# A change to a kernel

A Trainium2 kernel in raw Bass. Each change is traced through the code before it is run; then its result is given, and at the end why.

## The inputs

From the reference program:

~~~python
D_MODEL = 1024
BATCH = 1
SEQ = 256
DEPTH = 1
POOL_WIDTH = 512
POOL_WINDOWS = (2, 4, 8, 16)
POOL_GROUPS = len(POOL_WINDOWS)
POOL_GROUP_WIDTH = POOL_WIDTH // POOL_GROUPS
N_HEADS = 8
HEAD_DIM = 64
ATTN_WIDTH = N_HEADS * HEAD_DIM
N_IDX_HEADS = 4
IDX_DIM = 64
IDX_SCALE = (IDX_DIM ** -0.5) * (N_IDX_HEADS ** -0.5)
ATTN_SCALE = HEAD_DIM ** -0.5
TOPK_MAX = 256
Q_BLOCK = 128
REL_BUCKETS = 32
REL_MAX_DIST = 128
N_BRANCHES = 2
N_EXPERTS = 32
TOP_K_EXPERTS = 4
D_FF = D_MODEL
SWIGLU_LIMIT = 7.0
SWIGLU_ALPHA = 1.702
RMS_EPS = 1e-5
NEG_BIG = -1e30
SPLIT_SIZES = (POOL_WIDTH, ATTN_WIDTH, ATTN_WIDTH, ATTN_WIDTH,
               N_IDX_HEADS * IDX_DIM, IDX_DIM, N_IDX_HEADS, N_BRANCHES * D_MODEL)
D_IN = sum(SPLIT_SIZES)
kernel_name = "hybrid_pool_dsa_gated_moe_block"
_drawn_inputs = setup_inputs
def setup_inputs(seed: int = 0) -> dict:
    key = jax.random.key(seed)
    ks = jax.random.split(key, 20)
    f32 = jnp.float32
    nrm = lambda k, shape, sc: jax.random.normal(k, shape, f32) * sc
    return {
        "x": nrm(ks[0], (BATCH, SEQ, D_MODEL), 1.0),
        "mix_norm": 1.0 + nrm(ks[1], (DEPTH, D_MODEL), 0.02),
        "w_in": nrm(ks[2], (DEPTH, D_MODEL, D_IN), D_MODEL ** -0.5),
        "pool_w": nrm(ks[3], (DEPTH, POOL_GROUPS, POOL_GROUP_WIDTH, POOL_GROUP_WIDTH), POOL_GROUP_WIDTH ** -0.5),
        "pool_scale": 1.0 + nrm(ks[4], (DEPTH, POOL_WIDTH), 0.1),
        "w_branch_pool": nrm(ks[5], (DEPTH, POOL_WIDTH, D_MODEL), POOL_WIDTH ** -0.5),
        "w_branch_attn": nrm(ks[6], (DEPTH, ATTN_WIDTH, D_MODEL), ATTN_WIDTH ** -0.5),
        "rel_bias": nrm(ks[7], (REL_BUCKETS, N_HEADS), 0.5),
        "w_out": nrm(ks[8], (DEPTH, D_MODEL, D_MODEL), D_MODEL ** -0.5),
        "ffn_norm": 1.0 + nrm(ks[9], (DEPTH, D_MODEL), 0.02),
        "w_router": nrm(ks[10], (DEPTH, D_MODEL, N_EXPERTS), D_MODEL ** -0.5),
        "b_router": nrm(ks[11], (DEPTH, N_EXPERTS), 0.01),
        "w1": nrm(ks[12], (DEPTH, N_EXPERTS, D_MODEL, 2 * D_FF), D_MODEL ** -0.5),
        "b1": nrm(ks[13], (DEPTH, N_EXPERTS, 2 * D_FF), 0.01),
        "w2": nrm(ks[14], (DEPTH, N_EXPERTS, D_FF, D_MODEL), D_FF ** -0.5),
        "b2": nrm(ks[15], (DEPTH, N_EXPERTS, D_MODEL), 0.01),
        "final_norm": 1.0 + nrm(ks[16], (D_MODEL,), 0.02),
    }
def setup_inputs(seed=0):
    import zlib
    import numpy as np
    out = dict(_drawn_inputs(seed))
    spreads = {}
    factors = {'b1': 8.0, 'b2': 8.0, 'final_norm': 2.854}
    for name, (base, spread) in spreads.items():
        noise = np.random.default_rng([zlib.crc32(name.encode()), seed]).standard_normal(out[name].shape)
        drawn = base * np.exp(spread * noise) if base else spread * noise
        out[name] = __import__('jax').numpy.asarray(drawn.astype(out[name].dtype))
    for name, factor in factors.items():
        out[name] = (out[name] * factor).astype(out[name].dtype)
    return out
~~~

## The kernel

This version passes the check below. Parts that the changes do not touch are left out, as marked.

~~~python
import concourse.bass as bass
from concourse import mybir
from contextlib import ExitStack
import math
import numpy as np
P = 128
SEQ, D = 256, 1024
TB = SEQ // P
KD = D // P
HALF = 512
POOL_WINDOWS = (2, 4, 8, 16)
NH, DH = 8, 64
# ... lines 13 to 15 left out
NE, TOPE = 32, 4
F = D
# ... lines 18 to 20 left out
SLOTS = 64
ROUNDS = SEQ // SLOTS
# ... lines 23 to 26 left out
SLOT = 2048
FRING = 7
PIECE = SLOT // 2
# ... lines 30 to 33 left out
STEPS = 12
CHUNK = 2 * SLOT
# ... lines 36 to 38 left out
GROUP = 4
PAIRS = NE // 2
TURNS = GROUP * CHUNKS // ERING
K_ID, K_TRI, K_ONE, K_IOTA, K_FOLD, K_BAND = 0, 128, 256, 384, 448, 488
N_CONST = K_BAND + 12 * 128
R_MASK, R_COMB, R_COUNT = 5, 9, 11
def hybrid_block(nc, x, mix_cols, w_in, pool_w, pool_scale, w_bp, w_ba, rel_bias, w_out,
                 ffn_norm, ffn_cols, w_router, b_router, w12, b1, b2, final_norm, consts, bucket_hot, out):
# ... lines 47 to 51 left out
    with ctx:
        def sem(name):
            return ctx.enter_context(nc.semaphore(name))
        base = -(-nc.sbuf_base // 64) * 64
        floats = (nc.sbuf_usable_end - base) // 4
        ctx.enter_context(nc.sbuf_tensor("arena", [P, (nc.sbuf_usable_end - nc.sbuf_base) // 4 - 32], f32))
        top = [0]
        def at(name, off, n, dt=f32, parts=P):
            assert off + n <= floats, (name, off + n, floats)
            return nc.alloc_sbuf_tensor_at(name, [parts, n], dt, offset=base + 4 * off)[:, :]
        def new(name, n, dt=f32):
            off = top[0]
            top[0] = off + -(-n // 8) * 8
            return at(name, off, n, dt)
        hs = new("hs", TB * D).rearrange("p (b d) -> p b d", b=TB)
        cst = new("cst", K_BAND)
# ... lines 68 to 75 stand in the diff
        mcol = new("mcol", KD)
        pscale = new("pscale", 4)
        wiT = new("wiT", SEQ)[DI:DI + NIH, :]
        wi = new("wi", TB * NIH).rearrange("p (b i) -> p b i", b=TB)
        stat = new("stat", 64)
        sq, var, std, rstd = stat[:, 0:4], stat[:, 4:6], stat[:, 6:8], stat[:, 8:10]
        lsum, linv, nlmax, warm = stat[:, 10:12], stat[:, 12:14], stat[:, 14:16], stat[:, 16:18]
        hmax, nhmax, hsum, hinv = (stat[:, 20 + 4 * i:24 + 4 * i].rearrange("p (r b) -> p r b", r=2) for i in range(4))
        m8 = stat[:, 40:48]
        o_xs = top[0]
        xs = new("xs", TB * D).rearrange("p (b d) -> p b d", b=TB)
        o1 = top[0]
        r1 = new("r1", 7680)
        qT = r1[:, 0:1024].rearrange("p (b t) -> p b t", b=4)
        kT = r1[:, 1024:2048].rearrange("p (b t) -> p b t", b=4)
        qiT = r1[:, 2048:2560].rearrange("p (b t) -> p b t", b=2)
        kiT = r1[:, 2560:2816]
        relu = r1[:, 2816:3840].rearrange("p (r j s) -> p r j s", r=2, j=2)
        score = r1[:, 3840:4352].rearrange("p (b s) -> p b s", b=2)
        atth = at("atth", o1 + 2048, 1024, f32r).rearrange("p (g t) -> p g t", g=4)
        attl = at("attl", o1 + 3072, 1024, f32r).rearrange("p (g t) -> p g t", g=4)
        vv = r1[:, 4352:5376].rearrange("p (b c) -> p b c", b=2)
        logit = r1[:, 5376:6144].rearrange("p (r s) -> p r s", r=2)
        prob = r1[:, 6144:6912].rearrange("p (r s) -> p r s", r=2)
# ... lines 100 to 115 stand in the diff
        keepm = new("keepm", TB * SEQ).rearrange("p (b s) -> p b s", b=TB)
        poolw = new("poolw", 4 * P).rearrange("p (g d) -> p g d", g=4)
        o3 = top[0]
        r3 = new("r3", 3584)
        uu = r3[:, 0:1024].rearrange("p (b c) -> p b c", b=2)
        pooledT = r3[:, 1024:2048].rearrange("p (g t) -> p g t", g=4)
        band = r3[:, 2048:3584].rearrange("p (m t) -> p m t", t=P)
        mixh = at("mixh", o3, 1024, f32r).rearrange("p (g t) -> p g t", g=4)
        mixl = at("mixl", o3 + 2048, 1024, f32r).rearrange("p (g t) -> p g t", g=4)
        rt = r3[:, 2048:]
        lg = rt[:, 0:80].rearrange("p (b e) -> p b e", b=2)
        lgt = rt[:, 80:160].rearrange("p (b e) -> p b e", b=2)
        top8 = rt[:, 160:176].rearrange("p (b e) -> p b e", b=2)
        rep8 = rt[:, 176:192].rearrange("p (b e) -> p b e", b=2)
        emask = rt[:, 192:256].rearrange("p (b e) -> p b e", b=2)
        eexp = rt[:, 256:320].rearrange("p (b e) -> p b e", b=2)
        comb = rt[:, 320:386].rearrange("p (b e) -> p b e", b=2)
# ... lines 133 to 138 stand in the diff
        o_bias = top[0]
        bias = new("bias", NH * SEQ).rearrange("p (h s) -> p h s", h=NH)
        o_ring = top[0]
        ring = new("ring", FRING * SLOT).rearrange("p (r n) -> p r n", r=FRING)
# ... lines 143 to 148 stand in the diff
        o_hT = top[0]
# ... lines 150 to 155 stand in the diff
        row_dram = nc.dram_tensor("row_dram", (1, NH * SEQ), f32, kind="Internal").ap()
        skew_dram = nc.dram_tensor("skew_dram", (P, NH * SEQ), f32, kind="Internal").ap()
        ring_loaded = [sem(f"ring_loaded{i}") for i in range(FRING)]
        chunk_loaded = [sem(f"chunk_loaded{i}") for i in range(PLACES)]
        chunks_used = sem("chunks_used")
        high_ready, low_ready, piece_used = sem("high_ready"), sem("low_ready"), sem("piece_used")
        x_loaded = [sem(f"x_loaded{b}") for b in range(TB)]
# ... lines 163 to 165 left out
        router_loaded, b1_loaded, b2_loaded = sem("router_loaded"), sem("b1_loaded"), sem("b2_loaded")
# ... lines 167 to 188 left out
        counts_done = sem("counts_done")
        combT_done, combT_ready = sem("combT_done"), sem("combT_ready")
        count_ready = sem("count_ready")
        sel_ready = sem("sel_ready")
        pick_ready, gather_done, xgT_ready = sem("pick_ready"), sem("gather_done"), sem("xgT_ready")
        gpick_ready, gT_done, gT_ready = sem("gpick_ready"), sem("gT_done"), sem("gT_ready")
# ... lines 195 to 201 stand in the diff
        first = [
            (o_masks, END - ERING),
            (o_bias + 3 * CHUNK, END),
            (o_bias, END),
            (o_gates, END),
            (o_bias + CHUNK, END),
# ... lines 208 to 211 left out
            (o_xs, END - ERING),
        ]
        assert len(first) == PLACES and o_masks + SLOT == o3 and o_xs + SLOT == o1 and FRING == 7
        place = [at(f"place{i}", off, CHUNK) for i, (off, _) in enumerate(first)]
# ... lines 216 to 224 left out
        assert len({p[0] for p in slots}) == ERING
        gain_free = 2 * (1 + max(c for c, p in enumerate(plan) if first[p[0]][0] == o_masks))
# ... lines 227 to 234 left out
        def _(sp):
# ... lines 236 to 251 left out
            for w in (w_bp, w_ba, w_out):
                wk = w.rearrange("(k p) n -> p k n", p=P)
                for i in range(wk.shape[1] // 2):
                    load(use, wk[:, 2 * i:2 * i + 2, :], 2, D)
# ... lines 256 to 270 left out
            for c in range(END):
# ... lines 272 to 274 left out
                else:
                    sp.wait_ge(chunks_used, 2 * plan[c][2] + 2)
                chunk(c // CHUNKS, c % CHUNKS, place[plan[c][0]], chunk_loaded[plan[c][0]])
            def load_group(r, g):
                for c in range(GROUP * CHUNKS):
                    i = slots[c % ERING][0]
                    sp.wait_ge(chunks_used, (r * NE + g * GROUP) * STEPS + 2 * (c - ERING + 1))
                    chunk(g * GROUP + c // CHUNKS, c % CHUNKS, place[i], chunk_loaded[i])
            with sp.Fori(1, NE // GROUP) as g:
# ... lines 284 to 286 left out
            with sp.If(most > SLOTS):
                with sp.Fori(1, ROUNDS) as r:
                    with sp.Fori(0, NE // GROUP) as g:
                        load_group(r, g)
            for q in range(4):
                b, half = q // 2, slice(q % 2 * HALF, (q % 2 + 1) * HALF)
                sp.wait_ge(h_ready, 2 * TB + q + 1)
                sp.dma_start(out[b * P:(b + 1) * P, half], hs[:, b, half]).then_inc(out_saved, 16)
            sp.wait_ge(out_saved, 16 * 4)
        @block.gpsimd
        def _(pool):
# ... lines 298 to 304 left out
            pool.dma_start(skew_dram, row_dram.to_broadcast([P, NH * SEQ])).then_inc(skew_saved, 16)
            pool.wait_ge(skew_saved, 16)
            skewed = bass.AP(tensor=skew_dram.tensor, offset=P - 1, ap=[[NH * SEQ - 1, P], [SEQ, NH], [1, SEQ]])
            pool.dma_start(bias, skewed).then_inc(bias_loaded, 16)
            def causal(ready, t, b, fill, done):
                n = P * (b + 1)
                pool.wait_ge(ready, b + 1)
                nc.gpsimd.affine_select(out=t[:, b, 0:n], in_=t[:, b, 0:n], compare_op=ALU.is_ge, fill=fill,
                                        base=P * b, pattern=[[-1, n]], channel_multiplier=1).then_inc(done, 1)
# ... lines 314 to 316 left out
            pool.dma_start(gffn, ffn_norm.partition_broadcast(P)).then_inc(gffn_loaded, 16)
            pool.dma_start(wr, w_router.rearrange("(k p) e -> p k e", p=P)).then_inc(router_loaded, 16)
            pool.dma_start(br, b_router.partition_broadcast(P)).then_inc(router_loaded, 16)
            pool.dma_start(gcol, ffn_cols).then_inc(router_loaded, 16)
            causal(kept_ready, keepm, 1, NEG_BIG, keepm_ready)
            for n, q in enumerate(ORDER):
                half = slice(HALF * (q % 2), HALF * (q % 2 + 1))
                m = hs[:, q // 2, half]
# ... lines 325 to 331 stand in the diff
        @block.scalar
        def _(a):
            a.dma_start(cst, consts[:, 0:K_BAND]).then_inc(cst_loaded, 16)
            a.dma_start(mcol, mix_cols).then_inc(mcol_loaded, 16)
            def squares(i, order):
                for n, q in enumerate(order):
                    b, c = q // 2, q % 2
                    half = slice(c * HALF, (c + 1) * HALF)
# ... lines 340 to 343 left out
                    else:
                        a.wait_ge(scattered, 4 * PAIRS - 3 + n)
                    nc.scalar.activation(hs[:, b, half], YSUM[q][:, :] if i == 2 else xs[:, b, half], ACT.Square,
# ... lines 347 to 349 left out
            def root(i, b):
                a.wait_ge(var_ready, 2 * i + b + 1)
                nc.scalar.activation(std[:, b:b + 1], var[:, b:b + 1], ACT.Sqrt, scale=1.0 / D).then_inc(std_ready, 1)
            def fetch_root_table():
                nc.scalar.activation(warm[:, 0:1], warm[:, 1:2], ACT.Sqrt)
            def high(n):
# ... lines 356 to 359 left out
                nc.scalar.activation(piece_cols(wh[:, n % LOOK, :], n), ring_piece(n), ACT.Copy).then_inc(high_ready, 1)
            def normed_high():
                a.wait_ge(mcol_loaded, 16)
                for k in range(KD):
                    if k % 2 == 0:
                        a.wait_ge(tp_done, k // 2 + 1)
                    ins = nc.scalar.activation(hTh[:, k, :], bank[k // 2][:, (k % 2) * SEQ:(k % 2 + 1) * SEQ], ACT.Copy,
# ... lines 367 to 369 left out
            def merged_high(banks):
                for j in banks:
                    a.wait_ge(tp_done, 4 + j + 1)
                    nc.scalar.activation(hTh[:, 2 * j:2 * j + 2, :],
                                         bank[j][:, :].rearrange("p (k t) -> p k t", k=2), ACT.Copy).then_inc(tp_high, 1)
            def indexer_operands():
                a.wait_ge(piece_used, P_Q)
                for half in (slice(0, DI), slice(DI, 2 * DI)):
                    nc.scalar.activation(kiT[half, :], bank[5][0:DI, 0:SEQ], ACT.Copy).then_inc(idx_ready, 1)
                nc.scalar.activation(wiT, bank[5][DI:DI + NIH, 0:SEQ], ACT.Copy).then_inc(idx_ready, 1)
                nc.scalar.activation(qiT, bank[4][:, :].rearrange("p (b t) -> p b t", b=2), ACT.Copy)\
                    .then_inc(idx_ready, 1)
            def indexer_relu():
                for b in range(TB):
                    n = P * (b + 1)
                    a.wait_ge(sc_done, b + 1)
                    if b == 0:
                        nc.scalar.activation(wi, bank[5][:, 3 * P:3 * P + TB * NIH].rearrange("p (b i) -> p b i", b=TB),
                                             ACT.Copy).then_inc(idx_ready, 1)
# ... lines 389 to 394 left out
            def group_out(g):
                a.wait_ge(piece_used, P_Q + 4 * (g + 1))
                for b in range(2):
                    src = bank[2 * (g % 2) + b][:, :]
                    pair = src.rearrange("p (b t) -> p b t", b=2)
                    if g < 2:
                        nc.scalar.activation((qT if g == 0 else kT)[:, 2 * b:2 * b + 2, :], pair, ACT.Copy)\
                            .then_inc(half_evac, 1)
                    elif g < 4:
                        nc.scalar.activation((vv if g == 2 else uu)[:, b, :], src, ACT.Copy).then_inc(half_evac, 1)
                    else:
                        if g == 4:
                            a.wait_ge(row_saved, 16)
                        nc.scalar.activation(gates[:, (g - 4) // 2, b, HALF * (g % 2):HALF * (g % 2 + 1)], src, ACT.Copy)\
                            .then_inc(half_evac, 1)
            def pooled():
                for i in range(2):
                    a.wait_ge(pool_done, i + 1)
                    nc.scalar.activation(pooledT[:, 2 * i:2 * i + 2, :],
                                         bank[4 + i][:, :].rearrange("p (g t) -> p g t", g=2), ACT.Copy)\
                        .then_inc(pool_evac, 1)
            def mixed_high():
                a.wait_ge(poolw_loaded, 32)
                for g in range(4):
                    a.wait_ge(pool_done, 2 + g // 2 + 1)
                    nc.scalar.activation(mixh[:, g, :], bank[4 + g // 2][:, (g % 2) * SEQ:(g % 2 + 1) * SEQ], ACT.Copy,
                                         scale=pscale[:, g:g + 1]).then_inc(mix_high, 1)
            def exps(h):
# ... lines 423 to 426 left out
                for b, (s0, n) in enumerate(((0, P), (P, SEQ))):
# ... lines 428 to 430 left out
            def probs_transposed(h):
# ... lines 432 to 434 left out
                nc.scalar.activation(pT[:, h % 2, :], bank[4][:, 0:384], ACT.Copy).then_inc(pT_ready, 1)
            def attended_high(pr):
                a.wait_ge(pv_done, 2 * pr + 2)
                nc.scalar.activation(atth[:, pr, :], bank[5][:, 0:SEQ], ACT.Copy).then_inc(att_high, 1)
# ... lines 439 to 441 left out
            for n in range(N_PIECES):
# ... lines 443 to 464 left out
                    if q in (0, 1):
                        probs_transposed(2 * (p - 7) + q)
                    elif q == 2:
                        attended_high(p - 7)
                if n in (39, 41):
                    a.wait_ge(half_evac, 16)
# ... lines 471 to 476 stand in the diff
                a.wait_ge(tp_done, 8 + j + 1)
                nc.scalar.activation(xT[:, 2 * j:2 * j + 2, :],
                                     bank[j][:, :].rearrange("p (k t) -> p k t", k=2), ACT.Copy).then_inc(tp_evac, 1)
            for b in range(TB):
                root(1, b)
            a.wait_ge(parts_done, 1)
            nc.scalar.activation(parts, bank[2][:, 0:SEQ], ACT.Copy).then_inc(parts_ready, 1)
# ... lines 484 to 487 left out
            def copy_xgT(halves, h, buffer):
                a.wait_ge(gather_done, halves)
                nc.scalar.activation(xgT[buffer][:, 4 * h:4 * h + 4, :],
                                     GATHER[:, :].rearrange("p (k s) -> p k s", k=4), ACT.Copy).then_inc(xgT_ready, 1)
            def experts_round(r):
                copy_xgT(r * (2 * PAIRS + 2) + 1, 0, 0)
                if isinstance(r, int):
                    a.wait_ge(combT_done, 1)
                    for half in (slice(0, NE), slice(NE, 2 * NE)):
                        nc.scalar.activation(combT[half, :], bank[3][0:NE, 0:SEQ], ACT.Copy).then_inc(combT_ready, 1)
                copy_xgT(r * (2 * PAIRS + 2) + 2, 1, 0)
                with a.Fori(0, NE // GROUP) as g:
                    for i in range(GROUP):
                        u = r * NE + g * GROUP + i
                        a.wait_ge(gclip_ready, u + 1)
# ... lines 503 to 515 stand in the diff
            with a.If(most > SLOTS):
                with a.Fori(1, ROUNDS) as r:
                    experts_round(r)
                a.wait_ge(scattered, ROUNDS * 4 * PAIRS)
            fetch_root_table()
            squares(2, range(4))
        @block.vector
        def _(v):
            def square_sum(i, b, squares_needed):
                v.wait_ge(squares_ready, 4 * i + squares_needed)
                nc.vector.tensor_scalar(var[:, b:b + 1], sq[:, 2 * b:2 * b + 1], sq[:, 2 * b + 1:2 * b + 2], D * EPS,
# ... lines 527 to 531 left out
            def result(b, c):
                half = slice(c * HALF, (c + 1) * HALF)
                nc.vector.scalar_tensor_tensor(out=hs[:, b, half], in0=YSUM[2 * b + c][:, :], scalar=rstd[:, b:b + 1],
                                               in1=gfin[:, half], op0=ALU.mult, op1=ALU.mult).then_inc(h_ready, 1)
            def low(n):
                v.wait_ge(high_ready, n + 1)
                nc.vector.tensor_tensor(piece_cols(wl[:, n % LOOK, :], n), ring_piece(n),
                                        piece_cols(wh[:, n % LOOK, :], n).bitcast(f32), ALU.subtract)\
                    .then_inc(low_ready, 1)
            def normed_low():
                v.wait_ge(mcol_loaded, 16)
                for k in range(KD):
                    if k % 2 == 0:
                        v.wait_ge(tp_high, k // 2 + 1)
                    ins = nc.vector.scalar_tensor_tensor(out=hTl[:, k, :], in0=bank[k // 2][:, (k % 2) * SEQ:(k % 2 + 1) * SEQ],
                                                         scalar=mcol[:, k:k + 1], in1=hTh[:, k, :].bitcast(f32),
                                                         op0=ALU.mult, op1=ALU.subtract)
                    if k % 2:
                        ins.then_inc(tp_low, 1)
            def merged_low(banks):
                for j in banks:
                    v.wait_ge(tp_high, 4 + j + 1)
                    k = slice(2 * j, 2 * j + 2)
                    nc.vector.tensor_tensor(hTl[:, k, :], bank[j][:, :].rearrange("p (k t) -> p k t", k=2),
                                            hTh[:, k, :].bitcast(f32), ALU.subtract).then_inc(tp_low, 1)
# ... lines 557 to 585 left out
            def mixed_low():
                for g in range(4):
                    v.wait_ge(mix_high, g // 2 * 2 + 2)
                    nc.vector.scalar_tensor_tensor(out=mixl[:, g, :], in0=bank[4 + g // 2][:, (g % 2) * SEQ:(g % 2 + 1) * SEQ],
                                                   scalar=pscale[:, g:g + 1], in1=mixh[:, g, :].bitcast(f32),
                                                   op0=ALU.mult, op1=ALU.subtract).then_inc(mix_low, 1)
            def softmax_in(h):
# ... lines 593 to 606 left out
                for b, (s0, n) in enumerate(((0, P), (P, SEQ))):
# ... lines 608 to 613 left out
            def softmax_out(h):
# ... lines 615 to 618 left out
                for b, (s0, n) in enumerate(((0, P), (P, SEQ))):
# ... lines 620 to 622 left out
            def attended_low(pr):
                v.wait_ge(att_high, pr + 1)
                nc.vector.tensor_tensor(attl[:, pr, :], bank[5][:, 0:SEQ], atth[:, pr, :].bitcast(f32), ALU.subtract)\
                    .then_inc(att_low, 1)
            def gate_quarter(i, n):
                q = ORDER[n] if i else n
                b, half = q // 2, slice(HALF * (q % 2), HALF * (q % 2 + 1))
# ... lines 630 to 634 left out
                g = gates[:, i, b, half]
                nc.vector.tensor_tensor(g if i else hs[:, b, half], bank[4 * i + q][:, :], g, ALU.mult)\
# ... lines 637 to 672 left out
                elif n == 45:
                    merged_low((0, 1))
                    for i in (2, 3):
                        gate_quarter(1, i)
            nc.vector.memset(lg[:, :, NE:], MASKED)
            nc.vector.memset(posn, 0.0)
            nc.vector.memset(comb, 0.0)
# ... lines 680 to 689 stand in the diff
                else:
                    v.wait_ge(piece_used, N_PIECES)
                xh = xs[:, q // 2, HALF * (q % 2):HALF * (q % 2 + 1)]
                nc.vector.tensor_tensor(xh, bank[4 + q][:, :], xh, ALU.add).then_inc(x_ready, 1)
            for j in (0, 1):
                v.wait_ge(tp_done, 8 + j + 1)
                nc.vector.tensor_copy(xT[:, 2 * j:2 * j + 2, :],
# ... lines 697 to 700 left out
            for b in range(TB):
                inverse(1, b)
                nc.vector.scalar_tensor_tensor(out=hs[:, b, :], in0=xs[:, b, :], scalar=rstd[:, b:b + 1],
                                               in1=gffn, op0=ALU.mult, op1=ALU.mult).then_inc(h_ready, 1)
# ... lines 705 to 724 left out
            assert routed[0] == R_MASK
# ... lines 726 to 732 left out
            assert routed[0] == R_COMB
# ... lines 734 to 737 left out
            def make_picks(e):
                for b in range(TB):
                    for i in range(2):
                        ins = nc.vector.tensor_scalar(pick[:, b, i * SLOTS:(i + 1) * SLOTS], iota_r,
                                                      posn[:, b, bass.ds(e + i, 1)], None, ALU.is_equal)
                ins.then_inc(pick_ready, 1)
            def experts_round(r):
                if not isinstance(r, int):
                    v.wait_ge(scattered, r * (4 * PAIRS))
                    nc.vector.tensor_scalar(iota_r, iota_r, float(SLOTS), None, ALU.add).then_inc(iota_ready, 1)
                    v.wait_ge(iota_ready, r + 1)
                make_picks(0)
                if isinstance(r, int):
                    v.wait_ge(counts_done, 1)
                    link(nc.vector.tensor_reduce(cmax, bank[3][0:1, 0:NE], X, ALU.max))
                    assert routed[0] == R_COUNT
                    nc.vector.tensor_copy(count, cmax).then_inc(count_ready, 1)
                with v.Fori(0, NE // GROUP) as g:
                    for i in range(GROUP):
                        e = g * GROUP + i
                        u = r * NE + e
                        if i % 2 == 0:
                            v.wait_ge(gather_done, r * (2 * PAIRS + 2) + e + 2)
                            for b in range(TB):
                                for j in range(2):
                                    ins = nc.vector.tensor_scalar(gpick[:, b, j * SLOTS:(j + 1) * SLOTS], iota_r,
                                                                  posn[:, b, bass.ds(e + j, 1)],
                                                                  comb[:, b, bass.ds(e + j, 1)],
# ... lines 766 to 768 left out
                        v.wait_ge(chunks_used, u * STEPS + KD)
                        nc.vector.tensor_scalar(gclip, GA[:, :], LIMIT, None, ALU.min).then_inc(gclip_ready, 1)
                        nc.vector.tensor_scalar(uclip, UA[:, :], LIMIT, -LIMIT, ALU.min, ALU.max).then_inc(uclip_ready, 1)
                        v.wait_ge(uclip_ready, u + 1)
                        nc.vector.scalar_tensor_tensor(out=uclip, in0=uclip, scalar=1.0, in1=gclip,
                                                       op0=ALU.add, op1=ALU.mult).then_inc(gu_ready, 1)
                        v.wait_ge(sig_ready, u + 1)
# ... lines 776 to 784 stand in the diff
            with v.If(most > SLOTS):
                with v.Fori(1, ROUNDS) as r:
                    experts_round(r)
            v.wait_ge(gfin_loaded, 16)
            square_sum(2, 0, 2)
            inverse(2, 0)
# ... lines 791 to 797 left out
        def _(pe):
            mm = nc.tensor.matmul
# ... lines 800 to 811 left out
            def three(o, ah, al, bh, bl, start, stop, first_in_bank=True):
                mm(o, ah, bh, start=start and first_in_bank, stop=False, skip_group_check=True)
                mm(o, ah, bl, start=False, stop=False, skip_group_check=True)
                return mm(o, al, bh, start=False, stop=stop, skip_group_check=True)
            def piece_idx(n):
                h, l = piece_cols(wh[:, n % LOOK, :], n), piece_cols(wl[:, n % LOOK, :], n)
                for i in range(2):
                    k = 2 * (n - P_IDX) + i
                    for blk, (bk, c0) in enumerate(((bank[4], 0), (bank[4], SEQ), (bank[5], 0))):
                        c = slice(blk * P, (blk + 1) * P)
                        ins = three(bk[:, c0:c0 + SEQ], h[:, i, c], l[:, i, c], hTh[:, k, :], hTl[:, k, :],
                                    k == 0, k == KD - 1, c0 == 0)
                ins.then_inc(piece_used, 1)
            def piece_group(n):
# ... lines 826 to 829 left out
                for i in range(2):
                    k = 2 * kp + i
                    st, sp_ = k == 0, k == KD - 1
                    if g < 2:
                        for blk in range(4):
                            c = slice(blk * P, (blk + 1) * P)
                            ins = three(bank[2 * (g % 2) + blk // 2][:, (blk % 2) * SEQ:(blk % 2 + 1) * SEQ],
                                        h[:, i, c], l[:, i, c], hTh[:, k, :], hTl[:, k, :], st, sp_, blk % 2 == 0)
                    else:
                        for b in range(TB):
                            ins = three(bank[2 * (g % 2) + b][:, :], tok(hTh, k, b), tok(hTl, k, b),
                                        h[:, i, :], l[:, i, :], st, sp_)
                ins.then_inc(piece_used, 1)
            def piece_product(n, n0, nk, ah, al, banks, done, order):
                k = n - n0
                h, l = wh[:, n % LOOK, :], wl[:, n % LOOK, :]
                for i, q in enumerate(order):
# ... lines 847 to 850 left out
                    b, c = q // 2, slice((q % 2) * HALF, (q % 2 + 1) * HALF)
                    ins = three(banks[q][:, :], tok(ah, k, b), tok(al, k, b), h[:, c], l[:, c], k == 0, k == nk - 1)
# ... lines 853 to 855 left out
            def attention_branch():
                for c in range(2):
                    for k in range(4):
# ... lines 859 to 861 left out
                        h, l = wh[:, n % LOOK, c * HALF:(c + 1) * HALF], wl[:, n % LOOK, c * HALF:(c + 1) * HALF]
                        for b in range(TB):
                            ins = three(bank[4 + 2 * b + c][:, :], tok(atth, k, b), tok(attl, k, b), h, l, k == 0, k == 3)
# ... lines 865 to 870 left out
            def indexer_scores():
# ... lines 872 to 875 left out
                for b in range(TB):
                    for i in range(NIH):
                        r, c = DI * (i % 2), SEQ * (i // 2)
                        ins = mm(bank[4 + 2 * b + i % 2][:, c:c + P * (b + 1)], qiT[r:r + DI, i // 2, b * P:(b + 1) * P],
                                 kiT[r:r + DI, 0:P * (b + 1)], start=True, stop=True)
                    ins.then_inc(sc_done, 1)
            def pooling():
# ... lines 883 to 885 left out
                for g in range(4):
                    ug, bk, c = slice(g * P, (g + 1) * P), bank[4 + g // 2], (g % 2) * SEQ
                    mm(bk[:, c:c + P], uu[:, 0, ug], band[:, 3 * g, :], start=True, stop=True)
                    mm(bk[:, c + P:c + SEQ], uu[:, 0, ug], band[:, 3 * g + 1, :], start=True, stop=False)
                    ins = mm(bk[:, c + P:c + SEQ], uu[:, 1, ug], band[:, 3 * g + 2, :], start=False, stop=True)
                    if g % 2:
                        ins.then_inc(pool_done, 1)
            def mixing():
                pe.wait_ge(poolw_loaded, 32)
                for g in range(4):
                    pe.wait_ge(pool_evac, 1 + g // 2)
                    ins = mm(bank[4 + g // 2][:, (g % 2) * SEQ:(g % 2 + 1) * SEQ], poolw[:, g, :], pooledT[:, g, :],
# ... lines 898 to 900 left out
            def logits(p):
# ... lines 902 to 906 left out
                half = (slice(0, DH), slice(DH, 2 * DH))
                for i in range(2):
                    mm(bank[6 + i][:, 0:P], qT[half[i], p, 0:P], kT[half[i], p, 0:P], start=True, stop=True)
                for i in range(2):
                    mm(bank[6 + i][:, P:P + SEQ], qT[half[i], p, P:SEQ], kT[half[i], p, :], start=True, stop=True)\
# ... lines 912 to 921 left out
            def values(p):
                if p >= 1:
                    pe.wait_ge(att_low, p)
                for i in range(2):
                    pe.wait_ge(pT_ready, 2 * p + i + 1)
                    c = slice((2 * p + i) * DH, (2 * p + i + 1) * DH)
                    mm(bank[5][i * DH:(i + 1) * DH, 0:SEQ], vv[:, 0, c], pT[:, i, 0:SEQ], start=True, stop=False)
                for i in range(2):
                    c = slice((2 * p + i) * DH, (2 * p + i + 1) * DH)
                    mm(bank[5][i * DH:(i + 1) * DH, P:SEQ], vv[:, 1, c], pT[:, i, SEQ:SEQ + P], start=False, stop=True)\
# ... lines 932 to 934 left out
            for n in range(N_PIECES):
# ... lines 936 to 962 left out
                if n == 1:
                    pe.wait_ge(table_loaded, 32)
                    mm(bank[6][0:NH, 0:SEQ], table, hot, start=True, stop=True).then_inc(skew_done, 1)
                elif n == 21:
                    pooling()
                elif n == 23:
                    mixing()
                q, p = n % 4, n // 4
                if 24 <= n < 39:
                    if q in (0, 1):
                        transpose_probs(2 * (p - 6) + q)
# ... lines 974 to 983 stand in the diff
            transposes(xs, (0, 1), lambda b, c: (x_ready, 2 * c + b + 1))
            residual(0)
            residual(2)
            pe.wait_ge(wr_ready, 1)
            for k in range(KD):
                if k % 4 == 0:
                    pe.wait_ge(tp_evac, 4)
                o = bank[2][(k % 4) * NE:(k % 4 + 1) * NE, 0:SEQ]
# ... lines 992 to 1004 stand in the diff
            mm(bank[2][:, NE:2 * NE], ones, emask[:, 0, :], start=True, stop=False)
            mm(bank[2][:, NE:2 * NE], tri, emask[:, 1, :], start=False, stop=True).then_inc(rank_done, 1)
            for b in range(TB):
                ins = mm(bank[3][:, 0:NE], ones, emask[:, b, :], start=b == 0, stop=b == 1)
            ins.then_inc(counts_done, 1)
            residual(3)
            def gather(h):
                for k in range(4):
                    d = slice((4 * h + k) * P, (4 * h + k + 1) * P)
                    for b in range(TB):
                        ins = mm(GATHER[:, k * P:(k + 1) * P], hs[:, b, d], pick[:, b, :],
# ... lines 1016 to 1024 left out
            def expert(r, g, i):
                e = g * GROUP + i
                u, u4 = r * NE + e, r * (NE // GROUP) + g
                written_out = isinstance(g, int)
                pair = g * (GROUP // 2) + i // 2
                own = slice((i % 2) * SLOTS, (i % 2 + 1) * SLOTS)
                own_chunk = i * CHUNKS
                for k in range(KD):
                    if i % 2 == 0 and k % 4 == 0:
                        if written_out and i == 0 and k == 4:
                            gather(1)
                        pe.wait_ge(xgT_ready, r * (2 * PAIRS + 2) + 2 * pair + k // 4 + 1)
                    if k % 2 == 0:
                        pair_k = loaded_chunk(u4, own_chunk + k // 2, written_out)
                    w = pair_k[:, (k % 2) * SLOT:(k % 2 + 1) * SLOT]
                    for bk, c in ((GA, 0), (UA, F)):
                        for part, c1 in ((lo, c), (hi, c + HALF)):
                            ins = mm(bk[part, :], xgT[i // 2 % 2][:, k, own], w[:, c1:c1 + HALF],
                                     start=False, stop=k == KD - 1)
                    ins.then_inc(chunks_used, 1)
                if written_out:
# ... lines 1046 to 1048 left out
                    rows = slice((i % 2) * NE, (i % 2 + 1) * NE)
                    mm(YSUM[i][:, :], combT[rows, (i // 2) * P:(i // 2 + 1) * P], b2s[rows, :],
                       start=False, stop=True, skip_group_check=True)
                if i % 2 == 0:
                    pe.wait_ge(gpick_ready, r * PAIRS + pair + 1)
                    for b in range(TB):
                        ins = nc.tensor.transpose(YT[:, b * P:(b + 1) * P], gpick[:, b, :], ident)
                    ins.then_inc(gT_done, 1)
                    pe.wait_ge(pick_ready, r * (PAIRS + 1) + pair + 2)
                else:
                    pe.wait_ge(xgT_ready, r * (2 * PAIRS + 2) + 2 * pair + 3)
                gather(i % 2)
                pe.wait_ge(act_ready, u + 1)
                for c in range(4):
# ... lines 1063 to 1074 stand in the diff
                        rows4 = loaded_chunk(u4, own_chunk + j // 2, written_out).rearrange("p (k n) -> p k n", k=4)
                    w = rows4[:, 2 * (j % 2):2 * (j % 2) + 2, :]
                    for kk in range(2):
                        k = 2 * (j - KD) + kk
                        a_k = actT[:, (k % 4) * P + (k // 4) * SLOTS:(k % 4) * P + (k // 4 + 1) * SLOTS]
# ... lines 1080 to 1093 stand in the diff
            for b in range(TB):
                ins = nc.tensor.transpose(bank[3][0:NE, b * P:(b + 1) * P], comb[:, b, 0:NE], ident)
            ins.then_inc(combT_done, 1)
            for i in range(GROUP):
                expert(0, 0, i)
            with pe.Fori(1, NE // GROUP) as g:
                for i in range(GROUP):
# ... lines 1101 to 1103 left out
            with pe.If(most > SLOTS):
                with pe.Fori(1, ROUNDS) as r:
                    pe.wait_ge(pick_ready, r * (PAIRS + 1) + 1)
                    for h in range(2):
                        pe.wait_ge(xgT_ready, r * (2 * PAIRS + 2) + h)
                        gather(h)
                    with pe.Fori(0, NE // GROUP) as g:
                        for i in range(GROUP):
                            expert(r, g, i)
def constants():
# ... lines 1114 to 1119 left out
    c[:, K_IOTA:K_IOTA + SLOTS] = np.arange(1, SLOTS + 1)
    c[:, K_FOLD:K_FOLD + NE + 1] = s % NE == t[:, 0:NE + 1] % NE
    for g, w in enumerate(POOL_WINDOWS):
# ... lines 1123 to 1126 left out
        for i, m in enumerate(blocks):
            at = K_BAND + (3 * g + i) * P
            c[:, at:at + P] = m
# ... lines 1130 to 1138 left out
def kernel(x, mix_norm, w_in, pool_w, pool_scale, w_branch_pool, w_branch_attn, rel_bias, w_out, ffn_norm,
           w_router, b_router, w1, b1, w2, b2, final_norm):
    import concourse.bacc as bacc
    from concourse.bass_utils import run_bass_kernel_spmd
    arrays = {
        "x": x[0], "mix_cols": mix_norm[0].reshape(KD, P).T, "w_in": w_in[0], "pool_w": pool_w[0],
        "pool_scale": pool_scale[0].reshape(4, P).T, "w_branch_pool": w_branch_pool[0],
        "w_branch_attn": w_branch_attn[0], "rel_bias": rel_bias, "w_out": w_out[0],
        "ffn_norm": ffn_norm[0], "ffn_cols": ffn_norm[0].reshape(KD, P).T,
# ... lines 1148 to 1154 stand in the diff
    arrays = {f"in_{n}": np.ascontiguousarray(a) for n, a in arrays.items()}
    nc = bacc.Bacc("TRN2", target_bir_lowering=False, num_devices=1)
    args = [nc.dram_tensor(n, a.shape, mybir.dt.from_np(a.dtype), kind="ExternalInput").ap() for n, a in arrays.items()]
    out = nc.dram_tensor("out", (SEQ, D), mybir.dt.float32, kind="ExternalOutput").ap()
    hybrid_block(nc, *args, out)
    r = run_bass_kernel_spmd(nc, [arrays], core_ids=[0])
    return r.results[0]["out"].reshape(1, SEQ, D)
~~~

## The check

Each version is built for the chip and then run in the instruction-level simulator with its race detector on. The run must end, and the outputs must be finite and agree with the reference within bounds. A version can fail by a data race, a semaphore race, a deadlock, NaN or inf, wrong values, a read of memory that it has not written, or a refusal by the build. The simulator fills memory that was never written with NaN and refuses most reads of bytes that still belong to an earlier tile. The race detector takes semaphore waits and drains, with what follows from them, as order. Queue order serves between TensorE's matmuls and transposes, except in the row-tile case below; on another engine it does not order a compute instruction's write after an earlier compute instruction's read, whatever the distance. It also counts as data races, when nothing orders them, two engines on one PSUM bank and 32-partition quadrant, reads included; two matmuls from different row tiles of one tiling mode into one bank and quadrant; and two Pool instructions in which different Q7 cores both read or both write the same 16 partitions, the cores being counted from each operand's start partition. A wait on an engine's compute instruction covers its earlier compute instructions. Most reads of SBUF or PSUM bytes last written under another tensor's name are refused, padding included.

## Change 1, to the kernel above

~~~diff
--- before.py
+++ after.py
@@ -68,8 +68,9 @@
         ident, tri = cst[:, K_ID:K_ID + P], cst[:, K_TRI:K_TRI + P]
         ones, iota1 = cst[:, K_ONE:K_ONE + P], cst[:, K_IOTA:K_IOTA + SLOTS]
         fold = cst[:, K_FOLD:K_FOLD + NE + 1]
+        o_gffn = top[0]
         gffn = new("gffn", D)
-        ys = gffn.rearrange("p (c n) -> p c n", c=2)
+        ysh = nc.alloc_sbuf_tensor_at("ysh", [P, D], f32r, offset=base + 4 * o_gffn)[:, :].rearrange("p (c n) -> p c n", c=2)
         wr = new("wr", KD * NE).rearrange("p (k e) -> p k e", k=KD)
         br = new("br", NE)
         gcol = new("gcol", KD)
@@ -100,16 +101,17 @@
         pT = r1[:, 6912:7680].rearrange("p (r s) -> p r s", r=2)
         hot = r1[0:BUCKETS, 6144:6144 + SEQ]
         table = r1[0:BUCKETS, 6400:6400 + NH]
-        b1s = r1[:, 2048:2560]
+        bg = at("bg", o1 + 2048, HALF, f32r)
         b2s = r1[0:2 * NE, 2560:3072]
         xgT = [r1[:, o:o + 1024].rearrange("p (k s) -> p k s", k=KD) for o in (3072, 4352)]
-        gT = r1[:, 4096:4352]
+        gTh = at("gTh", o1 + 4096, SEQ, f32r)
+        gTl = at("gTl", o1 + 7296, SEQ, f32r)
         gclip = r1[:, 5376:5888]
         act = r1[:, 5888:6400]
         actT = r1[:, 6400:6912]
         parts = r1[:, 6400:6656]
         combT = r1[0:2 * NE, 6912:7168]
-        sel = r1[:, 7168:7232]
+        sel = at("sel", o1 + 7552, P, f32r)
         iota_r = r1[:, 7232:7296]
         o_masks = top[0]
         gfin = new("gfin", D)
@@ -133,6 +135,7 @@
         posn = rt[:, 386:454].rearrange("p (b e) -> p b e", b=2)
         cmax = rt[0:1, 454:455]
         uclip = rt[:, 464:976]
+        b1s = rt[:, 464:1488].rearrange("p (i n) -> p i n", i=2)
         pick = rt[:, 976:1232].rearrange("p (b s) -> p b s", b=TB)
         gpick = rt[:, 1232:1488].rearrange("p (b s) -> p b s", b=TB)
         count = at("count", o3 + 2048 + 456, 1, i32, 1)
@@ -143,6 +146,7 @@
         o_gates = top[0]
         gates = new("gates", TB * 2 * D).rearrange("p (i b c) -> p i b c", i=2, b=TB)
         skew = at("skew", o_gates, SEQ)[0:NH, :]
+        ysl = at("ysl", o_gates - SLOT, D, f32r).rearrange("p (c n) -> p c n", c=2)
         o_split = top[0]
         wh = new("wh", LOOK * PIECE, f32r).rearrange("p (i n) -> p i n", i=LOOK)
         wl = new("wl", LOOK * PIECE, f32r).rearrange("p (i n) -> p i n", i=LOOK)
@@ -150,6 +154,7 @@
         hTh = new("hTh", KD * SEQ, f32r).rearrange("p (k t) -> p k t", k=KD)
         hTl = new("hTl", KD * SEQ, f32r).rearrange("p (k t) -> p k t", k=KD)
         xT = at("xT", o_hT, KD * SEQ).rearrange("p (k t) -> p k t", k=KD)
+        bu = new("bu", HALF, f32r)
         bank = [ctx.enter_context(nc.psum_tensor(f"bank{i}", [P, HALF], f32)) for i in range(8)]
         GA, UA, GATHER, YT = bank[0:4]
         YSUM = bank[4:8]
@@ -195,7 +200,9 @@
         gclip_ready, sig_ready, act_ready = sem("gclip_ready"), sem("sig_ready"), sem("act_ready")
         uclip_ready, gu_ready = sem("uclip_ready"), sem("gu_ready")
         actT_done, actT_ready = sem("actT_done"), sem("actT_ready")
-        y_ready, y1_ready, scattered = sem("y_ready"), sem("y1_ready"), sem("scattered")
+        y_high, y_low, scattered = sem("y_high"), sem("y_low"), sem("scattered")
+        gT_low = sem("gT_low")
+        b1_high, b1_split = sem("b1_high"), sem("b1_split")
         iota_ready = sem("iota_ready")
         out_saved = sem("out_saved")
         END = GROUP * CHUNKS
@@ -325,7 +332,7 @@
                 pool.wait_ge(gated, 4 + n + 1)
                 nc.gpsimd.tensor_tensor(m, m, gates[:, 1, q // 2, half], ALU.add).then_inc(merged, 1)
             pool.wait_ge(piece_used, P_WO)
-            pool.dma_start(b1s, b1).then_inc(b1_loaded, 16)
+            pool.dma_start(b1s, b1.rearrange("i p n -> p i n")).then_inc(b1_loaded, 16)
             pool.dma_start(b2s, b2).then_inc(b2_loaded, 16)
             pool.wait_ge(chunks_used, gain_free)
             pool.dma_start(gfin, final_norm.partition_broadcast(P)).then_inc(gfin_loaded, 16)
@@ -471,6 +478,9 @@
                     for b in range(TB):
                         nc.scalar.activation(gates[:, (n - 39) // 2, b, :], gates[:, (n - 39) // 2, b, :], ACT.Sigmoid)\
                             .then_inc(gate_ready, 1)
+            a.wait_ge(b1_loaded, 16)
+            nc.scalar.activation(bg, b1s[:, 0, :], ACT.Copy).then_inc(b1_high, 1)
+            nc.scalar.activation(bu, b1s[:, 1, :], ACT.Copy).then_inc(b1_high, 1)
             fetch_root_table()
             squares(1, ORDER)
             for j in (2, 3):
@@ -503,13 +513,15 @@
                         nc.scalar.activation(act, gclip, ACT.Sigmoid, scale=ALPHA).then_inc(sig_ready, 1)
                         if i % 2 == 0:
                             a.wait_ge(gT_done, r * PAIRS + g * (GROUP // 2) + i // 2 + 1)
-                            nc.scalar.activation(gT, YT[:, 0:SEQ], ACT.Copy).then_inc(gT_ready, 1)
+                            nc.scalar.activation(gTh, YT[:, 0:SEQ], ACT.Copy).then_inc(gT_ready, 1)
                         copy_xgT(r * (2 * PAIRS + 2) + g * GROUP + i + 3, i % 2, (i // 2 + 1) % 2)
                         a.wait_ge(actT_done, u + 1)
                         nc.scalar.activation(actT, GA[:, :], ACT.Copy).then_inc(actT_ready, 1)
                         a.wait_ge(chunks_used, u * STEPS + STEPS)
                         own = slice((i % 2) * SLOTS, (i % 2 + 1) * SLOTS)
-                        nc.scalar.activation(ys[own, 0, :], YT[0:SLOTS, :], ACT.Copy).then_inc(y_ready, 1)
+                        for c in range(2):
+                            nc.scalar.activation(ysh[own, c, :], YT[c * SLOTS:(c + 1) * SLOTS, :], ACT.Copy)\
+                                .then_inc(y_high, 1)
             experts_round(0)
             a.wait_ge(count_ready, 1)
             most = a.value_load(count[0:1, 0:1], min_val=0, max_val=SEQ)
@@ -680,10 +692,19 @@
             nc.vector.memset(rep8, MASKED)
             nc.vector.tensor_copy(iota_r, iota1).then_inc(iota_ready, 1)
             def make_sel(e):
-                nc.vector.tensor_copy(sel, fold[:, bass.ds(e, 1)].to_broadcast([P, SLOTS])).then_inc(sel_ready, 1)
+                for half in (slice(0, SLOTS), slice(SLOTS, 2 * SLOTS)):
+                    ins = nc.vector.tensor_copy(sel[half, half], fold[half, bass.ds(e, 1)].to_broadcast([SLOTS, SLOTS]))
+                ins.then_inc(sel_ready, 1)
             v.wait_ge(router_loaded, 48)
             nc.vector.tensor_tensor(wr, wr, gcol.unsqueeze(2).to_broadcast([P, KD, NE]), ALU.mult).then_inc(wr_ready, 1)
+            nc.vector.memset(sel[0:SLOTS, SLOTS:2 * SLOTS].bitcast(f32), 0.0)
+            nc.vector.memset(sel[SLOTS:2 * SLOTS, 0:SLOTS].bitcast(f32), 0.0)
             make_sel(0)
+            for i, t in enumerate((bg, bu)):
+                v.wait_ge(b1_high, i + 1)
+                for lo_rows in (slice(NE, 2 * NE), slice(3 * NE, 4 * NE)):
+                    nc.vector.tensor_tensor(t[lo_rows, :], b1s[lo_rows, i, :], t[lo_rows, :].bitcast(f32), ALU.subtract)\
+                        .then_inc(b1_split, 1)
             for n, q in enumerate(ORDER):
                 if n < 3:
                     v.wait_ge(wo_done, n + 1)
@@ -776,9 +797,14 @@
                         v.wait_ge(gu_ready, u + 1)
                         nc.vector.tensor_tensor(act, uclip, act, ALU.mult).then_inc(act_ready, 1)
                         make_sel(e + 1)
-                        v.wait_ge(chunks_used, u * STEPS + STEPS)
+                        if i % 2 == 0:
+                            v.wait_ge(gT_ready, r * PAIRS + g * (GROUP // 2) + i // 2 + 1)
+                            nc.vector.tensor_tensor(gTl, YT[:, 0:SEQ], gTh.bitcast(f32), ALU.subtract).then_inc(gT_low, 1)
                         own = slice((i % 2) * SLOTS, (i % 2 + 1) * SLOTS)
-                        nc.vector.tensor_copy(ys[own, 1, :], YT[SLOTS:2 * SLOTS, :]).then_inc(y1_ready, 1)
+                        for c in range(2):
+                            v.wait_ge(y_high, 2 * u + c + 1)
+                            nc.vector.tensor_tensor(ysl[own, c, :], YT[c * SLOTS:(c + 1) * SLOTS, :],
+                                                    ysh[own, c, :].bitcast(f32), ALU.subtract).then_inc(y_low, 1)
             experts_round(0)
             v.wait_ge(count_ready, 1)
             most = v.value_load(count[0:1, 0:1], min_val=0, max_val=SEQ)
@@ -974,10 +1000,8 @@
                     elif q == 2:
                         values(p - 6)
             lo, hi = slice(0, SLOTS), slice(SLOTS, 2 * SLOTS)
-            def bias1(bk, q0):
-                for q, part in ((q0, lo), (q0 + 1, hi)):
-                    rows = slice(q * NE, (q + 1) * NE)
-                    mm(bk[part, :], sel[rows, :], b1s[rows, :], start=True, stop=False)
+            def bias1(bk, t):
+                mm(bk[:, :], sel, t, start=True, stop=False)
             def residual(q):
                 mm(YSUM[q][:, :], ident, xs[:, q // 2, HALF * (q % 2):HALF * (q % 2 + 1)], start=True, stop=False,
                    skip_group_check=True)
@@ -992,13 +1016,13 @@
                 ins = mm(o, wr[:, k, :], xT[:, k, :], start=k < 4, stop=k >= 4)
             ins.then_inc(parts_done, 1)
             pe.wait_ge(sel_ready, 1)
-            pe.wait_ge(b1_loaded, 16)
-            bias1(GA, 0)
+            pe.wait_ge(b1_split, 4)
+            bias1(GA, bg)
             pe.wait_ge(parts_ready, 1)
             for b in range(TB):
                 ins = mm(bank[3][:, b * NE:(b + 1) * NE], parts[:, b * P:(b + 1) * P], fold[:, 0:NE], start=True, stop=True)
             ins.then_inc(router_done, 1)
-            bias1(UA, 2)
+            bias1(UA, bu)
             residual(1)
             pe.wait_ge(routing, R_MASK)
             mm(bank[2][:, 0:NE], tri, emask[:, 0, :], start=True, stop=True)
@@ -1063,12 +1087,11 @@
                     ins = nc.tensor.transpose(GA[:, c * P:(c + 1) * P], act[:, c * P:(c + 1) * P], ident)
                 ins.then_inc(actT_done, 1)
                 pe.wait_ge(sel_ready, u + 2)
-                bias1(UA, 2)
+                bias1(UA, bu)
                 if i % 2 == 0:
-                    pe.wait_ge(gT_ready, r * PAIRS + pair + 1)
+                    pe.wait_ge(gT_low, r * PAIRS + pair + 1)
                 else:
-                    pe.wait_ge(y_ready, u)
-                    pe.wait_ge(y1_ready, u)
+                    pe.wait_ge(y_low, 2 * u)
                 pe.wait_ge(actT_ready, u + 1)
                 for j in range(KD, STEPS):
                     if j % 2 == 0:
@@ -1080,14 +1103,14 @@
                         for part, c1 in ((lo, 0), (hi, HALF)):
                             ins = mm(YT[part, :], a_k, w[:, kk, c1:c1 + HALF], start=k == 0, stop=k == KD - 1)
                     ins.then_inc(chunks_used, 1)
-                bias1(GA, 0)
+                bias1(GA, bg)
                 if i % 2:
-                    pe.wait_ge(y_ready, u + 1)
-                    pe.wait_ge(y1_ready, u + 1)
+                    pe.wait_ge(y_low, 2 * u + 2)
                     for b in range(TB):
+                        t = slice(b * P, (b + 1) * P)
                         for c in range(2):
-                            mm(YSUM[2 * b + c][:, :], gT[:, b * P:(b + 1) * P], ys[:, c, :],
-                               start=False, stop=True, skip_group_check=True).then_inc(scattered, 1)
+                            three(YSUM[2 * b + c][:, :], gTh[:, t], gTl[:, t], ysh[:, c, :], ysl[:, c, :],
+                                  False, True).then_inc(scattered, 1)
             pe.wait_ge(pick_ready, 1)
             gather(0)
             pe.wait_ge(routing, R_COUNT)
@@ -1148,7 +1171,7 @@
         "w_router": w_router[0], "b_router": b_router[0],
         "w12": np.concatenate((w1[0].reshape(NE, 4, 2, P, 2 * F).transpose(0, 1, 3, 2, 4).reshape(NE, 4, P, CHUNK),
                                w2[0].reshape(NE, 2, 4, P, D).transpose(0, 1, 3, 2, 4).reshape(NE, 2, P, CHUNK)), axis=1),
-        "b1": b1[0].reshape(NE, 4, HALF).transpose(1, 0, 2).reshape(4 * NE, HALF),
+        "b1": b1[0].reshape(NE, 4, HALF).transpose(1, 0, 2).repeat(2, axis=0).reshape(2, P, HALF),
         "b2": b2[0].reshape(NE, 2, HALF).transpose(1, 0, 2).reshape(2 * NE, HALF), "final_norm": final_norm,
         "consts": constants(), "bucket_hot": bucket_rows(),
     }
~~~

### Trace

**Step 1, the hunks in order.**
- `gffn` keeps its bytes; `ys` gives way to `ysh`, an f32r tensor at `o_gffn`.
- In the r1 area: `bg` at +2048, `gTh` at +4096, `gTl` at +7296, `sel` at +7552.
- `b1s` moves to `rt[:, 464:1488]`, over `uclip`, `pick` and `gpick`.
- `ysl` is a new f32r tensor, D floats at `o_gates - SLOT`. `bu` is new, after `hTl`.
- Semaphores: `y_high`, `y_low`, `gT_low`, `b1_high`, `b1_split` replace `y_ready` and `y1_ready`.
- Pool: the `b1s` DMA has a new shape. ScalarE: writes `bg`, `bu`, `gTh`, `ysh`.
- VectorE: zeroes and fills `sel`, makes the low rows of `bg`/`bu`, then `gTl` and `ysl`.
- TensorE: `bias1` is one matmul; waits are renamed; the scatter uses `three`.
- Host: b1 becomes [2, 128, 512].

**Step 2, r1 layout.** `bg` takes 2048..2560 and `b2s` starts at 2560. `gTh` takes 4096..4352, between the two `xgT` buffers (3072..4096 and 4352..5376). `combT` ends at 7168, `iota_r` is 7232..7296, `gTl` 7296..7552, `sel` 7552..7680. The r1 size is 7680. Nothing collides among these.

**Step 3, total space.** hs 2048, cst 488, gffn 1024, wr 256, br 32, three 8s, wiT 256, wi 8, stat 64, xs 2048 and r1 7680 give 13928. The mask area is 2048 by the assert (15976), r3 3584 (19560), bias 2048, ring 14336, gates 4096 (40040), hT 4096 (44136), bu 512 (44648). `LOOK` is not printed. With 4 the split area is 8192, for 52840 floats or 211360 bytes, against about 212992. It appears to fit with roughly 1.6 KB left; the exact base is not printed.

**Step 4, b1 values.** `repeat(2, axis=0)` on (4, NE, 512) gives q order 0,0,1,1 for i=0 and 2,2,3,3 for i=1. Rows 0..31 of `bg` are the rounded q0 and rows 32..63 become the remainder; likewise 64..95 and 96..127 for q1. `sel` has two diagonal blocks, so output rows 0..63 sum high and low of q0, and rows 64..127 those of q1. The off-diagonal blocks are zeroed by two memsets once. The numbers are right.

**Step 5, do `b1s` and `pick` clash?** `pick` is written by `make_picks(0)` on VectorE, after `v.wait_ge(b1_high, i + 1)` for i=1, so both ScalarE reads have ended. VectorE's own subtractions read `b1s` before; TensorE waits `b1_split` 4, and the long chain of routing waits on TensorE results that follow `bias1(GA, bg)` covers them. The earlier `mixl` under those bytes is read by the pool branch, before `P_WO` pieces are used. Closed.

**Step 6, gT.** For u=0: ScalarE waits `gT_done` 1, writes `gTh`, raises `gT_ready`. VectorE waits 1, subtracts from `YT[:, 0:SEQ]`, raises `gT_low`; TensorE waits `gT_low` 1 before it overwrites YT. At u=2 `gT_done` 2 comes from transposes behind the scatter of u=1, and a wait on an engine's compute instruction covers its earlier compute instructions, so old reads are over. Two engines are never on the YT bank together here.

**Step 7, y counts.** Each expert gives two `y_high` and two `y_low`. At u=0 VectorE waits 1 then 2; TensorE at u=1 waits `y_low` 2 before new YT writes, then 4 before the scatter. At u=2 nothing waits `y_low` explicitly, but 4 was met at u=1. While ScalarE reads YT rows 64..127, VectorE reads rows 0..63: different quadrants. `scattered` still gets four per pair. No count is missing.

**Step 8, whose bytes are under `ysl`?** The tensor covers `o_gates - 2048` to `o_gates - 1024`. `o_bias` plus bias 2048 plus ring 7 * 2048 = 14336 gives `o_gates = o_bias + 16384`, both sizes being multiples of 8. `first` has the entry `(o_bias + 3 * CHUNK, END)`, with `CHUNK = 2 * SLOT = 4096`. That is `place1`: `o_bias + 12288` to `o_bias + 16384`, which ends at `o_gates`. `ysl` is `o_bias + 14336` to `o_bias + 15360`, wholly inside `place1`, in its second half.

**Step 9, is `place1` retired before `ysl` is written?** The two entries with `END - ERING` are `o_masks` and `o_xs`; the first is the one whose bytes `gfin` takes after `gain_free`. `place1` carries `END`, so it serves to chunk 23 of the first group. The plan itself is left out, but the areas make the shape clear: bias and ring four chunks, gates one, split two, hT one, eight lasting places plus two short ones, ten entries in all as the line numbers suggest. `load_group` reloads lasting slots in every later group, `place[i]` again being a weight buffer.

**Step 10, first trips.** Expert 0 uses chunks 0..5 and raises `chunks_used` to 12. The sync queue refills a place when `chunks_used` reaches `2 * plan[c][2] + 2`, that is, as soon as its previous chunk is used, with no wait on `y_low`, `y_high` or `scattered`. VectorE writes `ysl[0:64]` at u=0 after `y_high` 1, which follows `chunks_used` 12, and `ysl[64:128]` at u=1 after 24. If `place1` held an early chunk, its refill is issued on a low `chunks_used` and VectorE never waits on `chunk_loaded`; DMA write and VectorE write lie unordered on the same bytes. If it still held an unread chunk, TensorE's weight read and VectorE's write could be unordered as well. In the middle group the pattern repeats: a place is refilled while four experts write `ysl` and TensorE reads it at u odd.

**Step 11, could it show as something else first?** TensorE reading `place1` with bytes last written as `ysl`, or the reverse, would be a refused read. That needs the overwriting to land first, while the unordered write pair exists already at that point. Wrong weights would come later still.

**Step 12, weighing.** The split of biases, the gT and y handshakes and the values hold. The fault is `ysl` laid inside the streaming buffer `place1`, whose DMA refills wait only for `chunks_used`. An unordered DMA and VectorE access to those bytes is expected on every schedule; the refused read ranks second, a build refusal over space third. The forecast is a data race.

Verdict before the run: it fails with a data race (chance of passing: 5 in 100).

### Result

The version failed with a data race.

~~~text
RaceCondition: Single-core race (core 0)
WRITE(ysl_80) without proper synchronization with prior op WRITE(place1_88) that updates chunk_loaded1 to 32, but this WRITE only waited on chunk_loaded1 >= 16. The prior op is SDMA packets on HWDGE queue of SP (qSPDynamicHW) engines 0,1,2,3,4,5,6,7,8,9,10,11,12,13,14,15 (#41 on engine 0).
Prior Instruction I-174 :  SP DMACopy wait:S[chunks_used]>=4 out=[dt.float32@place1_88_set:[[4096, 128], [1, 4096]]] in=[dt.float32@in_w12_set+5767168:[[4096, 128], [1, 4096]]] queue=qSPDynamicHW mode=Copy oob_is_err=True cce_op=AluOpType.bypass single_packet=False ant_dge_precooked=True  update:S[chunk_loaded1]+=16
Current Instruction I-1853 : DVE TensorTensor wait:S[y_high]>=R[DVE_tmp_1850] out=[dt.float32r@ysl_80_set:[[1024, 64], [1, 512]]] in=[dt.float32@bank3_set:[[512, 64], [1, 512]], dt.float32@ysh_52_set:[[1024, 64], [1, 512]]] op=AluOpType.subtract  update:S[y_low]++1
~~~

## Trying a fix

Step 10 found it: `ysl_80` lies in `place1_88`; I-174 (`chunks_used` >= 4) raises `chunk_loaded1` to 32, but DVE's I-1853 is ordered only after 16. `ysl` needs bytes free before expert 0 ends: `place0` beyond `gfin`, once that place, likely refilled with chunk 10, stops after chunk 0.

~~~diff
--- before.py
+++ after.py
@@ -147,5 +147,5 @@
         gates = new("gates", TB * 2 * D).rearrange("p (i b c) -> p i b c", i=2, b=TB)
         skew = at("skew", o_gates, SEQ)[0:NH, :]
-        ysl = at("ysl", o_gates - SLOT, D, f32r).rearrange("p (c n) -> p c n", c=2)
+        ysl = at("ysl", o_masks + D, D, f32r).rearrange("p (c n) -> p c n", c=2)
         o_split = top[0]
         wh = new("wh", LOOK * PIECE, f32r).rearrange("p (i n) -> p i n", i=LOOK)
@@ -208,5 +208,5 @@
         END = GROUP * CHUNKS
         first = [
-            (o_masks, END - ERING),
+            (o_masks, ERING),
             (o_bias + 3 * CHUNK, END),
             (o_bias, END),
~~~

`ysl` now takes the bytes of `keepm` and `poolw`, beside `gfin`, with no new space. Limit 8 should leave `place0` only chunk 0, so `gain_free` becomes 2, and `ysl` is first written after `chunks_used` 12. Chunks 10 to 23 should cycle over the eight lasting places and keep `slots` distinct. The risk is the left-out plan: its use of the limit, or load counts tied to the old order. The other handshakes hold. Chance of passing: 83 in 100.

The patched version passed the check.

The run confirms that `ysl` beside `gfin` and the limit `ERING` pass together; neither was tested alone, and the patched version was not run on a chip. The patch cures the fault and keeps the whole split. It gives up the later use of `place0` as a weight buffer. Chunk 10 there, the cycle over eight places and `gain_free` at 2 were guesses at the left-out plan; the pass fits them but prints none of them.

## Why change 1 failed

The check counts two writes to the same bytes as a race unless waits or drains, what follows from them, or a queue order that it accepts, order them. Before the change `ys` lay in `gffn`, outside every printed place, so no load into one of those could reach it; four entries of `first` are left out. A refill's wait for `chunks_used` protected TensorE's weight reads, and nothing more was needed.

On a chip the data would be at risk (not run): if the DMA lands last, the remainders are lost; if VectorE lands last, expert 1's w2 chunk is damaged. The architecture page calls unsynchronised access to one memory a real hazard.

The trace in hindsight. The forecast was right. Step 8 decided it by adding up the offsets and putting `ysl` in `place1`; step 10 then found that refills wait only for `chunks_used`. Step 10 left open which chunk `place1` held. The input offset in the message, 11 * 524288, settles it as chunk 11, and the wait for 4 points to chunk 1 before it, which fits the ten places of step 9. That step's count of areas rests on left-out lines. Step 3 assumed `LOOK` = 4; the failing version did build, so space sufficed, and the patched version needs no more.

To carry over. When a change lays a new buffer at a computed offset in an arena, convert that offset and every streaming place to one base and compare the ranges. Where they overlap, check that every load into the place, and every read of what it loads, is ordered before or after the buffer's use, by waits on either side or because the place is retired before the buffer's first write.
